# A change to a kernel

A Trainium2 kernel in Tile. Each change is traced through the code before it is run; then its result is given, and at the end why.

## The inputs

From the reference program:

~~~python
D_MODEL = 2048
BATCH = 1
SEQ = 1024
DEPTH = 1
D_MIX = D_MODEL
SB_HEADS = 8
SB_HEAD_DIM = 128
SB_WIDTH = SB_HEADS * SB_HEAD_DIM
DF_HEADS = 8
DF_QK_DIM = 64
DF_V_DIM = 2 * DF_QK_DIM
DF_WIDTH = DF_HEADS * DF_V_DIM
ROPE_DIM = DF_QK_DIM // 4
ROPE_THETA = 500000.0
PLE_DIM = 256
Q_BLOCK = 128
NORM_EPS = 1e-6
SUBLN_EPS = 1e-5
LAMBDA_STD = 0.1
IN_SIZES = (SB_WIDTH, SB_WIDTH, SB_WIDTH, SB_WIDTH,
            DF_HEADS * 2 * DF_QK_DIM, DF_HEADS * 2 * DF_QK_DIM,
            DF_WIDTH, DF_WIDTH)
IN_COLS = sum(IN_SIZES)
kernel_name = "hybrid_stickbreak_diffattn_ple"
_drawn_inputs = setup_inputs
def setup_inputs(seed: int = 0) -> dict:
    key = jax.random.key(seed)
    ks = jax.random.split(key, 16)
    f32 = jnp.float32
    nrm = lambda k, shape, scale: jax.random.normal(k, shape, f32) * scale
    return {
        "x": nrm(ks[0], (BATCH, SEQ, D_MODEL), 1.0),
        "p": nrm(ks[1], (DEPTH, BATCH, SEQ, PLE_DIM), 1.0),
        "norm_mix_g": 1.0 + nrm(ks[2], (DEPTH, D_MODEL), 0.02),
        "w_in": nrm(ks[3], (DEPTH, D_MODEL, IN_COLS), D_MODEL ** -0.5),
        "lambda_q1": nrm(ks[4], (DEPTH, DF_QK_DIM), LAMBDA_STD),
        "lambda_k1": nrm(ks[5], (DEPTH, DF_QK_DIM), LAMBDA_STD),
        "lambda_q2": nrm(ks[6], (DEPTH, DF_QK_DIM), LAMBDA_STD),
        "lambda_k2": nrm(ks[7], (DEPTH, DF_QK_DIM), LAMBDA_STD),
        "subln_g": 1.0 + nrm(ks[8], (DEPTH, DF_V_DIM), 0.02),
        "w_out": nrm(ks[9], (DEPTH, D_MIX, D_MODEL), D_MIX ** -0.5),
        "norm_ple_g": 1.0 + nrm(ks[10], (DEPTH, D_MODEL), 0.02),
        "w_ple_gate": nrm(ks[11], (DEPTH, D_MODEL, D_MODEL), D_MODEL ** -0.5),
        "w_ple_proj": nrm(ks[12], (DEPTH, PLE_DIM, D_MODEL), PLE_DIM ** -0.5),
        "norm_final_g": 1.0 + nrm(ks[13], (D_MODEL,), 0.02),
    }
def setup_inputs(seed=0):
    import zlib
    import numpy as np
    out = dict(_drawn_inputs(seed))
    spreads = {}
    factors = {'norm_mix_g': 3.93,
     'lambda_k1': 6.312,
     'lambda_q2': 6.707,
     'subln_g': 69.371,
     'norm_ple_g': 200.0,
     'norm_final_g': 21.283,
     'p': 3.172,
     'w_ple_gate': 4.517,
     'w_ple_proj': 3.175}
    for name, (base, spread) in spreads.items():
        noise = np.random.default_rng([zlib.crc32(name.encode()), seed]).standard_normal(out[name].shape)
        drawn = base * np.exp(spread * noise) if base else spread * noise
        out[name] = __import__('jax').numpy.asarray(drawn.astype(out[name].dtype))
    for name, factor in factors.items():
        out[name] = (out[name] * factor).astype(out[name].dtype)
    return out
~~~

## The kernel

This version passes the check below. Lines that stand in the diff are not repeated here, as marked.

~~~python
import math
from contextlib import ExitStack
import numpy as np
import concourse.bass as bass
import concourse.tile as tile
from concourse import mybir
from concourse import bacc as _bacc
from concourse.bass_utils import run_bass_kernel_spmd
F32 = mybir.dt.float32
F32R = mybir.dt.float32r
BF16 = mybir.dt.bfloat16
AF = mybir.ActivationFunctionType
ALU = mybir.AluOpType
AX = mybir.AxisListType
P = 128
D = 2048
S = 1024
HALF = 512
NK = D // P
H = 8
SB_SCALE = 128.0 ** -0.5
DF_SCALE = 64.0 ** -0.5
EPS = 1e-6
SUB_EPS = 1e-5
LAM0 = 0.8 - 0.6 * math.exp(0.0)
NEG = -1.0e30
def build(nc, tc, ap):
    with ExitStack() as ctx:
        _body(ctx, nc, tc, ap)
def _body(ctx, nc, tc, ap):
# ... lines 31 to 364 stand in the diff
    a["gvec"] = c(np.stack([g.reshape(NK, P).T for g in (norm_mix_g[0], norm_ple_g[0], norm_final_g)], axis=1))
    a["subg"] = c(subln_g.reshape(P, 1))
    a["lamv"] = c(np.broadcast_to(np.stack([lambda_q1[0], lambda_k1[0], lambda_q2[0], lambda_k2[0]])[None], (P, 4, 64)))
    a["ident"] = np.eye(P, dtype=np.float32)
    bf = mybir.dt.np(BF16)
    a["identb"] = np.eye(P, dtype=np.float32).astype(bf)
    i = np.arange(P)
    m = np.zeros((P, 2, P), np.float32)
    m[:, 0, :] = np.where(i[None, :] > i[:, None], 0.0, NEG)
    m[:, 1, :] = np.where(i[None, :] >= i[:, None], 0.0, NEG)
    a["masks"] = m.astype(bf)
    pos = np.arange(S - 1, -1, -1, dtype=np.float32)
    inv = (np.float32(500000.0) ** (-np.arange(0, 16, 2, dtype=np.float32) / np.float32(16))).astype(np.float32)
    ang = (pos[:, None] * inv[None, :]).astype(np.float32)
    co, si = np.cos(ang).T, np.sin(ang).T
    rope = np.zeros((2, P, S), np.float32)
    rope[0] = 1.0
    for b in (0, 64):
        rope[0, b:b + 8] = co
# ... lines 384 to 390 stand in the diff
    nc = _bacc.Bacc("TRN2", target_bir_lowering=False, num_devices=1)
    aps = {k: nc.dram_tensor(k, v.shape, mybir.dt.from_np(v.dtype), kind="ExternalInput").ap() for k, v in arrays.items()}
    aps["out"] = nc.dram_tensor("out_0_dram", (D, S), F32, kind="ExternalOutput").ap()
    with tile.TileContext(nc) as tc:
        build(nc, tc, aps)
    if not nc.is_finalized():
        nc.finalize()
    r = run_bass_kernel_spmd(nc, [arrays], core_ids=[0])
    o = np.asarray(r.results[0]["out_0_dram"]).reshape(D, S)
    return np.ascontiguousarray(o[:, ::-1].T)[None]
~~~

## The check

Each version is built for the chip and then run in the instruction-level simulator with its race detector on. The run must end, and the outputs must be finite and agree with the reference within bounds. A version can fail by a data race, a semaphore race, a deadlock, NaN or inf, wrong values, a read of memory that it has not written, or a refusal by the build. The simulator fills memory that was never written with NaN and refuses most reads of bytes that still belong to an earlier tile. Tile gives a tile its slot at its first write; tiles of one tag take their slots in the order in which the code first writes them, while other ready work may be reordered; a deadlock over slots is found when the kernel is built.

## Change 1, to the kernel above

~~~diff
--- before.py
+++ after.py
@@ -31,334 +31,403 @@
     PSUM = bass.MemoryType.PSUM
     const = ctx.enter_context(tc.tile_pool(name="const", bufs=1))
     xp = ctx.enter_context(tc.tile_pool(name="xp", bufs=1))
-    wp = ctx.enter_context(tc.tile_pool(name="wp", bufs=3))
-    ev = ctx.enter_context(tc.tile_pool(name="ev", bufs=2))
-    pp = ctx.enter_context(tc.tile_pool(name="pp", bufs=2, space=PSUM))
+    wp = ctx.enter_context(tc.tile_pool(name="wp", bufs=2))
+    ev = ctx.enter_context(tc.tile_pool(name="ev", bufs=1))
+    pp = ctx.enter_context(tc.tile_pool(name="pp", bufs=1, space=PSUM))
     dram = ctx.enter_context(tc.tile_pool(name="dram", bufs=1, space=bass.MemoryType.DRAM))
+    V, G, A, T = nc.vector, nc.gpsimd, nc.scalar, nc.tensor
     def cload(name, shape, dt=F32):
         t = const.tile(shape, dt, name=name, tag=name)
         nc.sync.dma_start(t, ap[name])
         return t
+    lastw = [None]
+    def load(dst, src):
+        if lastw[0] is None:
+            return nc.sync.dma_start(dst, src)
+        with tc.issue_after(lastw[0].ins):
+            return nc.sync.dma_start(dst, src)
+    def f32t(name, n=HALF):
+        return ev.tile([P, n], F32, name=name, tag="f32", bufs=4)
     gvec = cload("gvec", [P, 3, NK])
     subg_raw = cload("subg", [P, 1])
     ident = cload("ident", [P, P])
     identb = cload("identb", [P, P], BF16)
     masks = cload("masks", [P, 2, P], BF16)
-    onesd = const.tile([P, P], F32, name="onesd", tag="onesd")
-    nc.gpsimd.memset(onesd, 1.0 / D)
-    onesh = const.tile([P, P], F32, name="onesh", tag="onesh")
-    nc.gpsimd.memset(onesh, 1.0 / P)
+    ones = const.tile([P, P], F32, name="ones", tag="ones")
+    G.memset(ones, 1.0 / P)
     eps6 = const.tile([P, 1], F32, name="eps6", tag="eps6")
-    nc.gpsimd.memset(eps6, EPS)
+    G.memset(eps6, EPS)
     eps5 = const.tile([P, 1], F32, name="eps5", tag="eps5")
-    nc.gpsimd.memset(eps5, SUB_EPS)
+    G.memset(eps5, SUB_EPS)
     subg = const.tile([P, 1], F32, name="subg2", tag="subg2")
-    nc.vector.tensor_scalar(subg, subg_raw, 1.0 - LAM0, None, op0=ALU.mult)
-    lamv = cload("lamv", [P, 4, 64])
-    lprod = const.tile([P, 2, 64], F32, name="lprod", tag="lprod")
-    nc.vector.tensor_tensor(lprod, lamv[:, 0::2, :], lamv[:, 1::2, :], op=ALU.mult)
+    V.tensor_scalar(subg, subg_raw, 1.0 - LAM0, None, op0=ALU.mult)
+    lamv = f32t("lamv").rearrange("p (a b) -> p a b", a=8)[:, 0:4, :]
+    nc.sync.dma_start(lamv, ap["lamv"])
+    lprod = f32t("lprod").rearrange("p (a b) -> p a b", a=8)[:, 0:2, :]
+    V.tensor_tensor(lprod, lamv[:, 0::2, :], lamv[:, 1::2, :], op=ALU.mult)
     lsum = const.tile([P, 2], F32, name="lsum", tag="lsum")
-    nc.vector.reduce_sum(lsum, lprod, axis=AX.X)
-    nc.scalar.activation(lsum, lsum, AF.Exp)
+    V.reduce_sum(lsum, lprod, axis=AX.X)
+    A.activation(lsum, lsum, AF.Exp)
     lam = const.tile([P, 1], F32, name="lam", tag="lam")
-    nc.vector.tensor_tensor(lam, lsum[:, 0:1], lsum[:, 1:2], op=ALU.subtract)
-    nc.vector.tensor_scalar(lam, lam, LAM0, None, op0=ALU.add)
-    def rstd_from(ms, eps_t, eps, out, n):
-        nc.scalar.activation(out, ms, AF.Ln, bias=eps_t[:, 0:1])
-        nc.scalar.activation(out, out, AF.Exp, scale=-0.5)
-        t = ev.tile([P, n], F32, name="nt", tag="f32")
-        nc.gpsimd.tensor_tensor(t, out, out, op=ALU.mult)
-        nc.vector.scalar_tensor_tensor(t, ms, eps, t, op0=ALU.add, op1=ALU.mult)
-        nc.vector.tensor_scalar(t, t, -0.5, 1.5, op0=ALU.mult, op1=ALU.add)
-        nc.gpsimd.tensor_tensor(out, out, t, op=ALU.mult)
+    V.tensor_tensor(lam, lsum[:, 0:1], lsum[:, 1:2], op=ALU.subtract)
+    V.tensor_scalar(lam, lam, LAM0, None, op0=ALU.add)
+    def rstd_from(ms, scale, eps_t, eps, out, n):
+        A.activation(out, ms, AF.Ln, bias=eps_t[:, 0:1], scale=scale)
+        A.activation(out, out, AF.Exp, scale=-0.5)
+        t = f32t("nt", n)
+        G.tensor_tensor(t, out, out, op=ALU.mult)
+        V.scalar_tensor_tensor(t, ms, eps / scale, t, op0=ALU.add, op1=ALU.mult)
+        V.tensor_scalar(t, t, -0.5 * scale, 1.5, op0=ALU.mult, op1=ALU.add)
+        G.tensor_tensor(out, out, t, op=ALU.mult)
     class SumSq:
-        def __init__(self, n):
-            self.acc = ev.tile([P, HALF], F32, name=f"ssq{n}", tag="ssq", bufs=1)
+        def __init__(self):
+            self.acc = ev.tile([P, HALF], F32, name="ssq", tag="ssq")
             self.first = True
         def add(self, t):
             if self.first:
-                nc.scalar.activation(self.acc, t, AF.Square)
+                A.activation(self.acc, t, AF.Square)
                 self.first = False
             else:
-                s = ev.tile([P, HALF], F32, name="sq", tag="f32")
-                nc.scalar.activation(s, t, AF.Square)
-                nc.gpsimd.tensor_tensor(self.acc, self.acc, s, op=ALU.add)
+                s = f32t("sq")
+                A.activation(s, t, AF.Square)
+                G.tensor_tensor(self.acc, self.acc, s, op=ALU.add)
         def rstd(self, tag):
-            ps = pp.tile([P, HALF], F32, name="ssps", tag="t")
-            nc.tensor.matmul(ps, onesd, self.acc, start=True, stop=True)
-            out = ev.tile([P, HALF], F32, name="rstd", tag=tag, bufs=1)
-            rstd_from(ps, eps6, EPS, out, HALF)
+            ps = pp.tile([P, HALF], F32, name="ssps", tag="tp")
+            T.matmul(ps, ones, self.acc, start=True, stop=True)
+            out = f32t("rstd2") if tag is None else ev.tile([P, HALF], F32, name="rstd", tag=tag)
+            rstd_from(ps, 1.0 / NK, eps6, EPS, out, HALF)
             return out
-    def split_scaled(kt, src, gcol):
-        h = xp.tile([P, HALF], F32R, name=f"xh{kt}", tag=f"xh{kt}")
-        l = xp.tile([P, HALF], F32R, name=f"xl{kt}", tag=f"xl{kt}")
-        if gcol is None:
-            nc.scalar.copy(h, src)
-            nc.vector.tensor_tensor(l, src, h.bitcast(F32), op=ALU.subtract)
-        else:
-            nc.scalar.activation(h, src, AF.Copy, scale=gcol)
-            nc.vector.scalar_tensor_tensor(l, src, gcol, h.bitcast(F32), op0=ALU.mult, op1=ALU.subtract)
+    PROD = ((0, 0), (2, 2), (5, 5), (4, 4), (3, 3), (6, 1), (1, 6))
+    def x_forms(pool, j, raw, g1=None, g2=None):
+        f0 = raw.rearrange("p a (b n) -> p (a b) n", b=2)
+        if g1 is not None:
+            V.tensor_scalar(raw[:, 0, :], raw[:, 0, :], g1, None, op0=ALU.mult)
+            V.tensor_scalar(raw[:, 1, :], raw[:, 1, :], g2, None, op0=ALU.mult)
+        f1 = pool.tile([P, 4, 256], F32, name="f1", tag="st")
+        G.tensor_tensor(f1[:, 0, :], f0[:, 0, :], f0[:, 2, :], op=ALU.add)
+        G.tensor_tensor(f1[:, 1, :], f0[:, 0, :], f0[:, 1, :], op=ALU.subtract)
+        V.tensor_tensor(f1[:, 2, :], f1[:, 0, :], f0[:, 1, :], op=ALU.subtract)
+        V.tensor_tensor(f1[:, 3, :], f0[:, 3, :], f1[:, 2, :], op=ALU.subtract)
+        h = xp.tile([P, 7, 256], F32R, name=f"xh{j}", tag=f"xh{j}")
+        l = xp.tile([P, 7, 256], F32R, name=f"xl{j}", tag=f"xl{j}")
+        A.copy(h[:, 0:3, :], f0[:, 1:4, :])
+        V.tensor_tensor(l[:, 0:3, :], f0[:, 1:4, :], h[:, 0:3, :].bitcast(F32), op=ALU.subtract)
+        A.copy(h[:, 3:7, :], f1)
+        V.tensor_tensor(l[:, 3:7, :], f1, h[:, 3:7, :].bitcast(F32), op=ALU.subtract)
         return h, l
-    def unit(wsrc, X):
-        acc = [pp.tile([P, HALF], F32, name=f"acc{c}", tag="acc") for c in range(2)]
-        for pc in range(4):
-            raw = wp.tile([P, 2, 2, 2, P], F32, name="wraw", tag="wraw")
-            nc.sync.dma_start(raw, wsrc[pc])
-            hi = wp.tile([P, 2, 2, 2, P], F32R, name="whi", tag="whi")
-            lo = wp.tile([P, 2, 2, 2, P], F32R, name="wlo", tag="wlo")
-            nc.scalar.copy(hi, raw)
-            nc.vector.tensor_tensor(lo, raw, hi.bitcast(F32), op=ALU.subtract)
-            for k2 in range(2):
-                for kh in range(2):
-                    xh, xl = X[pc * 2 + k2 + 8 * kh]
-                    first = pc == 0 and k2 == 0 and kh == 0
-                    last = pc == 3 and k2 == 1 and kh == 1
-                    for c in range(2):
-                        nc.tensor.matmul(acc[c], hi[:, k2, kh, c, :], xh, start=first, stop=False)
-                        nc.tensor.matmul(acc[c], hi[:, k2, kh, c, :], xl, start=False, stop=False)
-                        nc.tensor.matmul(acc[c], lo[:, k2, kh, c, :], xh, start=False, stop=last)
-        return acc
+    def unit(wsrc, X, emit, filler=None, a0b=1):
+        acc = [pp.tile([P, 2, 256], F32, name=f"acc{i}", tag=f"acc{i}", bufs=a0b if i == 0 else 1) for i in range(4)]
+        for j in range(8):
+            w = wp.tile([P, 8, P], F32, name="w", tag="w", bufs=3)
+            lastw[0] = nc.sync.dma_start(w[:, 0:4, :], wsrc[j])
+            G.tensor_tensor(w[:, 4:6, :], w[:, 0, None, :].broadcast_to([P, 2, P]), w[:, 1:3, :], op=ALU.subtract)
+            G.tensor_tensor(w[:, 6, :], w[:, 1, :], w[:, 5, :], op=ALU.subtract)
+            G.tensor_tensor(w[:, 7, :], w[:, 6, :], w[:, 3, :], op=ALU.subtract)
+            wh = wp.tile([P, 7, P], F32R, name="wh", tag="wh")
+            wl = wp.tile([P, 7, P], F32R, name="wl", tag="wl")
+            A.copy(wh, w[:, 1:8, :])
+            V.tensor_tensor(wl, w[:, 1:8, :], wh.bitcast(F32), op=ALU.subtract)
+            xh, xl = X[j]
+            for n, (xi, wi) in enumerate(PROD):
+                o = acc[n // 2][:, n % 2, :]
+                st = j == 0 and n % 2 == 0
+                sp = j == 7
+                T.matmul(o, wh[:, wi, :], xh[:, xi, :], start=st, stop=False, skip_group_check=True)
+                T.matmul(o, wh[:, wi, :], xl[:, xi, :], start=False, stop=False, skip_group_check=True)
+                T.matmul(o, wl[:, wi, :], xh[:, xi, :], start=False, stop=sp, skip_group_check=True)
+            if filler is not None:
+                filler()
+        p1, p2 = acc[0][:, 0, :], acc[0][:, 1, :]
+        p6, p7 = acc[1][:, 0, :], acc[1][:, 1, :]
+        p5, p3 = acc[2][:, 0, :], acc[2][:, 1, :]
+        p4 = acc[3][:, 0, :]
+        f0 = f32t("f0")
+        f1 = f32t("f1")
+        u2 = ev.tile([P, 256], F32, name="u2", tag="u2")
+        u3 = ev.tile([P, 256], F32, name="u3", tag="u3")
+        with tc.high_priority():
+            A.copy(u2, p1)
+            V.tensor_tensor(f0[:, 256:], u2, p2, op=ALU.add)
+            V.tensor_tensor(u2, u2, p6, op=ALU.add)
+            V.tensor_tensor(u3, u2, p7, op=ALU.add)
+            V.tensor_tensor(u2, u2, p5, op=ALU.add)
+            V.tensor_tensor(f1[:, 256:], u2, p3, op=ALU.add)
+            V.tensor_tensor(f1[:, 0:256], u3, p5, op=ALU.add)
+            V.tensor_tensor(f0[:, 0:256], u3, p4, op=ALU.subtract)
+        emit(f0, f1)
     mixed_d = dram.tile([2, NK, P, HALF], F32, name="mixed_d", tag="mixed_d")
     k_d = dram.tile([2 * H, 2, P, HALF], F32R, name="k_d", tag="k_d")
     v_d = dram.tile([2 * H, 2, P, HALF], F32R, name="v_d", tag="v_d")
-    with tc.tile_pool(name="at", bufs=2) as at:
+    def attention(at, half, hd, qh, ql, K, VV, sg, steps):
+        sb = hd < H
+        nkey = HALF * len(K)
+        nb = nkey // P
+        def scores(r0, rb):
+            z = pp.tile([P, S], F32, name="z", tag="z")
+            rs = slice(rb * P, rb * P + P)
+            for ki, (kh_, kl_) in enumerate(K):
+                c0 = min(rb * P, HALF - 256) if ki == 0 else 0
+                o = z[:, ki * HALF + c0:(ki + 1) * HALF]
+                T.matmul(o, qh[r0, rs], kh_[r0, c0:], start=True, stop=False)
+                T.matmul(o, qh[r0, rs], kl_[r0, c0:], start=False, stop=False)
+                T.matmul(o, ql[r0, rs], kh_[r0, c0:], start=False, stop=(ki == 1))
+                if ki == 0:
+                    T.matmul(z[:, rs], identb, masks[:, 0 if sb else 1, :], start=False, stop=True)
+            return z
+        for pr in range(2):
+            ws = []
+            for rb in (2 * pr, 2 * pr + 1):
+                off = rb * P
+                vw = slice(off, nkey)
+                if sb:
+                    z = scores(slice(0, P), rb)
+                    pt = at.tile([P, S], F32, name="pt", tag="bt", bufs=3)
+                    bt = at.tile([P, S], F32, name="bt", tag="bt", bufs=3)
+                    st = at.tile([P, S], F32, name="st", tag="st")
+                    A.activation(pt[:, vw], z[:, vw], AF.Sigmoid, scale=-SB_SCALE)
+                    A.activation(bt[:, vw], z[:, vw], AF.Sigmoid, scale=SB_SCALE)
+                    G.tensor_scalar(st[:, off:off + 1], pt[:, off:off + 1], 0.0, 1.0, op0=ALU.mult, op1=ALU.add)
+                    V.tensor_tensor_scan(st[:, off + 1:nkey], pt[:, off:nkey - 1], pt[:, off:nkey - 1], initial=1.0, op0=ALU.mult, op1=ALU.bypass)
+                    G.tensor_tensor(bt[:, vw], st[:, vw], bt[:, vw], op=ALU.mult)
+                    ws.append(bt)
+                else:
+                    e = []
+                    r = []
+                    for c in range(2):
+                        z = scores(slice(64 * c, 64 * c + 64), rb)
+                        mx = at.tile([P, 1], F32, name="mx", tag="mx", bufs=8)
+                        V.reduce_max(mx, z[:, vw], axis=AX.X)
+                        V.tensor_scalar(mx, mx, -DF_SCALE, None, op0=ALU.mult)
+                        et = at.tile([P, S], F32, name="et", tag="bt", bufs=3)
+                        l = at.tile([P, 1], F32, name="l", tag="l", bufs=8)
+                        A.activation(et[:, vw], z[:, vw], AF.Exp, bias=mx[:, 0:1], scale=DF_SCALE, accum_out=l)
+                        V.reciprocal(l, l)
+                        e.append(et)
+                        r.append(l)
+                    V.tensor_tensor(r[1], r[1], lam, op=ALU.mult)
+                    G.tensor_scalar(e[1][:, vw], e[1][:, vw], r[1][:, 0:1], 0.0, op0=ALU.mult, op1=ALU.add)
+                    V.scalar_tensor_tensor(e[0][:, vw], e[0][:, vw], r[0][:, 0:1], e[1][:, vw], op0=ALU.mult, op1=ALU.subtract)
+                    ws.append(e[0])
+                yield
+            av = pp.tile([P, 2 * P], F32, name="av", tag="av")
+            for g0 in range(2 * pr, nb, 2):
+                tp = pp.tile([P, 2, 2, P], F32, name="tp", tag="tp")
+                wh = at.tile([P, 2, 2, P], F32R, name="awh", tag="awh", bufs=2)
+                wl = at.tile([P, 2, 2, P], F32R, name="awl", tag="awl", bufs=2)
+                for j in range(2):
+                    for b in range(2):
+                        if g0 + j < 2 * pr + b:
+                            continue
+                        T.transpose(tp[:, j, b, :], ws[b][:, (g0 + j) * P:(g0 + j + 1) * P], ident)
+                if g0 == 2 * pr:
+                    parts = [(slice(0, 1), slice(0, 1)), (slice(1, 2), slice(0, 2))]
+                    V.tensor_scalar(wh[:, 0, 1, :], tp[:, 1, 1, :], 0.0, None, op0=ALU.mult)
+                    V.tensor_scalar(wl[:, 0, 1, :], tp[:, 1, 1, :], 0.0, None, op0=ALU.mult)
+                else:
+                    parts = [(slice(0, 2), slice(0, 2))]
+                for a, b in parts:
+                    A.copy(wh[:, a, b, :], tp[:, a, b, :])
+                    V.tensor_tensor(wl[:, a, b, :], tp[:, a, b, :], wh[:, a, b, :].bitcast(F32), op=ALU.subtract)
+                for j in range(2):
+                    blk = g0 + j
+                    vh_, vl_ = VV[blk // 4]
+                    first = blk == 2 * pr
+                    last = blk == nb - 1
+                    whj = wh[:, j, :, :].rearrange("p a b -> p (a b)")
+                    wlj = wl[:, j, :, :].rearrange("p a b -> p (a b)")
+                    T.matmul(av, vh_[:, blk % 4, :], whj, start=first, stop=False)
+                    T.matmul(av, vl_[:, blk % 4, :], whj, start=False, stop=False)
+                    T.matmul(av, vh_[:, blk % 4, :], wlj, start=False, stop=last)
+                yield
+            ms_ = slice(pr * 2 * P, (pr + 1) * 2 * P)
+            if sb:
+                V.tensor_tensor(sg[:, ms_], av, sg[:, ms_], op=ALU.mult)
+            else:
+                sq = f32t("sqv", 2 * P)
+                A.activation(sq, av, AF.Square)
+                V.scalar_tensor_tensor(sg[:, ms_], av, subg[:, 0:1], sg[:, ms_], op0=ALU.mult, op1=ALU.mult)
+                msq = pp.tile([P, 2 * P], F32, name="msq", tag="tp")
+                T.matmul(msq, ones, sq, start=True, stop=True)
+                rs_ = f32t("rsub", 2 * P)
+                rstd_from(msq, 1.0, eps5, SUB_EPS, rs_, 2 * P)
+                G.tensor_tensor(sg[:, ms_], sg[:, ms_], rs_, op=ALU.mult)
+            yield
+        nc.sync.dma_start(mixed_d[half, hd], sg)
+    class Filler:
+        def __init__(self):
+            self.g = None
+            self.n = 1
+        def set(self, g, n):
+            self.flush()
+            self.g, self.n = g, n
+        def __call__(self):
+            if self.g is not None:
+                for _ in range(self.n):
+                    if next(self.g, 1):
+                        self.g = None
+                        return
+        def flush(self):
+            if self.g is not None:
+                for _ in self.g:
+                    pass
+                self.g = None
+    fill = Filler()
+    with tc.tile_pool(name="at", bufs=1) as at:
         for half in (1, 0):
             tsl = slice(half * HALF, half * HALF + HALF)
             X = []
-            ss = SumSq(half)
-            for i in range(NK):
-                kt = (i // 2) + 8 * (i % 2)
-                xt = ev.tile([P, HALF], F32, name="xt", tag="xt")
-                nc.sync.dma_start(xt, ap["xT"][kt * P:(kt + 1) * P, tsl])
-                X.append((kt, split_scaled(kt, xt, gvec[:, 0, kt:kt + 1])))
-                ss.add(xt)
-            X = dict(X)
+            ss = SumSq()
+            for j in range(8):
+                raw = at.tile([P, 2, HALF], F32, name="raw", tag="bt", bufs=3)
+                for i in range(2):
+                    kt = j + 8 * i
+                    load(raw[:, i, :], ap["xT"][kt * P:(kt + 1) * P, tsl])
+                    ss.add(raw[:, i, :])
+                X.append(x_forms(at, j, raw, gvec[:, 0, j:j + 1], gvec[:, 0, j + 8:j + 9]))
             rstd = ss.rstd("rstd")
-            cosT = at.tile([P, HALF], F32, name="cosT", tag="cosT", bufs=1)
-            sinT = at.tile([P, HALF], F32, name="sinT", tag="sinT", bufs=1)
-            nc.sync.dma_start(cosT, ap["rope"][0, :, tsl])
-            nc.sync.dma_start(sinT, ap["rope"][1, :, tsl])
             for hd in range(2 * H):
                 sb = hd < H
                 wsrc = ap["w_in"][hd]
-                acc = unit(wsrc[0], X)
-                qk = []
-                for c, nm in ((0, "q"), (1, "k")):
-                    f = ev.tile([P, HALF], F32, name=nm + "f", tag="f32")
-                    nc.vector.tensor_tensor(f, acc[c], rstd, op=ALU.mult)
-                    if not sb:
-                        sw = ev.tile([P, HALF], F32, name="sw", tag="sw", bufs=1)
-                        nc.vector.stream_shuffle(sw, f, [i + 8 if i < 8 else i - 8 if i < 16 else i for i in range(32)])
-                        nc.gpsimd.tensor_tensor(sw, sw, sinT, op=ALU.mult)
-                        nc.gpsimd.tensor_tensor(f, f, cosT, op=ALU.mult)
-                        nc.gpsimd.tensor_tensor(f, f, sw, op=ALU.add)
-                    hi = at.tile([P, HALF], F32R, name=nm + "h", tag=nm + "h")
-                    lo = at.tile([P, HALF], F32R, name=nm + "l", tag=nm + "l")
-                    nc.scalar.copy(hi, f)
-                    nc.vector.tensor_tensor(lo, f, hi.bitcast(F32), op=ALU.subtract)
-                    qk.append((hi, lo))
-                (qh, ql), ko = qk
-                acc = unit(wsrc[1], X)
-                vf = ev.tile([P, HALF], F32, name="vf", tag="f32")
-                nc.vector.tensor_tensor(vf, acc[0], rstd, op=ALU.mult)
-                sg = at.tile([P, HALF], F32, name="sg", tag="sg")
-                gf = ev.tile([P, HALF], F32, name="gf", tag="f32")
-                nc.vector.tensor_tensor(gf, acc[1], rstd, op=ALU.mult)
-                if sb:
-                    nc.scalar.activation(sg, gf, AF.Sigmoid)
-                else:
-                    nc.scalar.activation(sg, gf, AF.Exp, scale=-1.0)
-                    nc.scalar.activation(sg, sg, AF.Ln, bias=1.0)
-                    nc.scalar.activation(sg, sg, AF.Exp, scale=-1.0)
-                nc.gpsimd.tensor_tensor(sg, sg, gf, op=ALU.mult)
-                vps = pp.tile([P, 4, P], F32, name="vps", tag="t")
-                for j in range(4):
-                    nc.tensor.transpose(vps[:, j, :], vf[:, j * P:(j + 1) * P], ident)
-                vh = at.tile([P, 4, P], F32R, name="vh", tag="vh")
-                vl = at.tile([P, 4, P], F32R, name="vl", tag="vl")
-                nc.scalar.copy(vh, vps)
-                nc.vector.tensor_tensor(vl, vps, vh.bitcast(F32), op=ALU.subtract)
+                st = {}
+                if hd == H:
+                    cs = at.tile([P, 2, HALF], F32, name="cs", tag="st")
+                    load(cs, ap["rope"][:, :, tsl])
+                def emit_vg(f0, f1):
+                    V.tensor_tensor(f0, f0, rstd, op=ALU.mult)
+                    V.tensor_tensor(f1, f1, rstd, op=ALU.mult)
+                    sg = at.tile([P, HALF], F32, name="sg", tag="sg", bufs=2)
+                    if sb:
+                        A.activation(sg, f1, AF.Sigmoid)
+                    else:
+                        A.activation(sg, f1, AF.Exp, scale=-1.0)
+                        A.activation(sg, sg, AF.Ln, bias=1.0)
+                        A.activation(sg, sg, AF.Exp, scale=-1.0)
+                    G.tensor_tensor(sg, sg, f1, op=ALU.mult)
+                    vps = pp.tile([P, 4, P], F32, name="vps", tag="tp")
+                    for j in range(4):
+                        T.transpose(vps[:, j, :], f0[:, j * P:(j + 1) * P], ident)
+                    vh = at.tile([P, 4, P], F32R, name="vh", tag="vh", bufs=2)
+                    vl = at.tile([P, 4, P], F32R, name="vl", tag="vl", bufs=2)
+                    A.copy(vh, vps)
+                    V.tensor_tensor(vl, vps, vh.bitcast(F32), op=ALU.subtract)
+                    st["sg"], st["v"] = sg, (vh, vl)
+                def emit_qk(f0, f1):
+                    out = []
+                    for f, nm in ((f0, "q"), (f1, "k")):
+                        V.tensor_tensor(f, f, rstd, op=ALU.mult)
+                        if not sb:
+                            sw = f32t("sw")
+                            V.stream_shuffle(sw, f, [i + 8 if i < 8 else i - 8 if i < 16 else i for i in range(32)])
+                            G.tensor_tensor(sw, sw, cs[:, 1, :], op=ALU.mult)
+                            G.tensor_tensor(f, f, cs[:, 0, :], op=ALU.mult)
+                            G.tensor_tensor(f, f, sw, op=ALU.add)
+                        hi = at.tile([P, HALF], F32R, name=nm + "h", tag=nm + "h")
+                        lo = at.tile([P, HALF], F32R, name=nm + "l", tag=nm + "l")
+                        A.copy(hi, f)
+                        V.tensor_tensor(lo, f, hi.bitcast(F32), op=ALU.subtract)
+                        out.append((hi, lo))
+                    st["q"], st["k"] = out
+                unit(wsrc[1], X, emit_vg, fill)
+                unit(wsrc[0], X, emit_qk, fill)
+                fill.flush()
+                (qh, ql), ko = st["q"], st["k"]
+                vh, vl = st["v"]
                 if half == 1:
-                    nc.gpsimd.dma_start(k_d[hd, 0], ko[0])
-                    nc.gpsimd.dma_start(k_d[hd, 1], ko[1])
-                    nc.gpsimd.dma_start(v_d[hd, 0], vh.rearrange("p a b -> p (a b)"))
-                    nc.gpsimd.dma_start(v_d[hd, 1], vl.rearrange("p a b -> p (a b)"))
+                    for j in range(2):
+                        G.dma_start(k_d[hd, j], ko[j])
+                        G.dma_start(v_d[hd, j], st["v"][j].rearrange("p a b -> p (a b)"))
                     K = [ko]
-                    V = [(vh, vl)]
+                    VV = [st["v"]]
                 else:
                     k2 = []
                     v2 = []
                     for j in range(2):
                         t = at.tile([P, HALF], F32R, name=f"k2{j}", tag=f"k2{j}")
-                        nc.gpsimd.dma_start(t, k_d[hd, j])
+                        G.dma_start(t, k_d[hd, j])
                         k2.append(t)
                         t = at.tile([P, 4, P], F32R, name=f"v2{j}", tag=f"v2{j}")
-                        nc.gpsimd.dma_start(t.rearrange("p a b -> p (a b)"), v_d[hd, j])
+                        G.dma_start(t.rearrange("p a b -> p (a b)"), v_d[hd, j])
                         v2.append(t)
                     K = [ko, k2]
-                    V = [(vh, vl), v2]
-                nkey = HALF * len(K)
-                mix = at.tile([P, HALF], F32, name="mix", tag="mix")
-                def scores(r0, rb):
-                    z = pp.tile([P, S], F32, name="z", tag="z")
-                    rs = slice(rb * P, rb * P + P)
-                    for ki, (kh_, kl_) in enumerate(K):
-                        c0 = min(rb * P, HALF - 256) if ki == 0 else 0
-                        o = z[:, ki * HALF + c0:(ki + 1) * HALF]
-                        nc.tensor.matmul(o, qh[r0, rs], kh_[r0, c0:], start=True, stop=False)
-                        nc.tensor.matmul(o, qh[r0, rs], kl_[r0, c0:], start=False, stop=False)
-                        nc.tensor.matmul(o, ql[r0, rs], kh_[r0, c0:], start=False, stop=(ki == 1))
-                        if ki == 0:
-                            nc.tensor.matmul(z[:, rs], identb, masks[:, 0 if sb else 1, :], start=False, stop=True)
-                    return z
-                for pr in range(2):
-                    ws = []
-                    for rb in (2 * pr, 2 * pr + 1):
-                        off = rb * P
-                        vw = slice(off, nkey)
-                        if sb:
-                            z = scores(slice(0, P), rb)
-                            pt = at.tile([P, S], F32, name="pt", tag="pt")
-                            bt = at.tile([P, S], F32, name="bt", tag="bt", bufs=3)
-                            st = at.tile([P, S], F32, name="st", tag="st", bufs=1)
-                            nc.scalar.activation(pt[:, vw], z[:, vw], AF.Sigmoid, scale=-SB_SCALE)
-                            nc.scalar.activation(bt[:, vw], z[:, vw], AF.Sigmoid, scale=SB_SCALE)
-                            nc.gpsimd.memset(st[:, off:off + 1], 1.0)
-                            nc.vector.tensor_tensor_scan(st[:, off + 1:nkey], pt[:, off:nkey - 1], pt[:, off:nkey - 1], initial=1.0, op0=ALU.mult, op1=ALU.bypass)
-                            nc.gpsimd.tensor_tensor(bt[:, vw], st[:, vw], bt[:, vw], op=ALU.mult)
-                            ws.append(bt)
-                        else:
-                            e = []
-                            r = []
-                            for c in range(2):
-                                z = scores(slice(64 * c, 64 * c + 64), rb)
-                                mx = at.tile([P, 1], F32, name="mx", tag="mx", bufs=8)
-                                nc.vector.reduce_max(mx, z[:, vw], axis=AX.X)
-                                nc.vector.tensor_scalar(mx, mx, -DF_SCALE, None, op0=ALU.mult)
-                                et = at.tile([P, S], F32, name="et", tag="pt" if c else "bt", bufs=2 if c else 3)
-                                l = at.tile([P, 1], F32, name="l", tag="l", bufs=8)
-                                nc.scalar.activation(et[:, vw], z[:, vw], AF.Exp, bias=mx[:, 0:1], scale=DF_SCALE, accum_out=l)
-                                nc.vector.reciprocal(l, l)
-                                e.append(et)
-                                r.append(l)
-                            nc.vector.tensor_tensor(r[1], r[1], lam, op=ALU.mult)
-                            nc.gpsimd.tensor_scalar(e[1][:, vw], e[1][:, vw], r[1][:, 0:1], 0.0, op0=ALU.mult, op1=ALU.add)
-                            nc.vector.scalar_tensor_tensor(e[0][:, vw], e[0][:, vw], r[0][:, 0:1], e[1][:, vw], op0=ALU.mult, op1=ALU.subtract)
-                            ws.append(e[0])
-                    av = pp.tile([P, 2 * P], F32, name="av", tag="t")
-                    nb = nkey // P
-                    for g0 in range(2 * pr, nb, 2):
-                        tp = pp.tile([P, 2, 2, P], F32, name="tp", tag="t")
-                        wh = at.tile([P, 2, 2, P], F32R, name="wh", tag="wh")
-                        wl = at.tile([P, 2, 2, P], F32R, name="wl", tag="wl")
-                        for j in range(2):
-                            for b in range(2):
-                                if g0 + j < 2 * pr + b:
-                                    continue
-                                nc.tensor.transpose(tp[:, j, b, :], ws[b][:, (g0 + j) * P:(g0 + j + 1) * P], ident)
-                        if g0 == 2 * pr:
-                            parts = [(slice(0, 1), slice(0, 1)), (slice(1, 2), slice(0, 2))]
-                            nc.vector.memset(wh[:, 0, 1, :].bitcast(F32), 0.0)
-                            nc.vector.memset(wl[:, 0, 1, :].bitcast(F32), 0.0)
-                        else:
-                            parts = [(slice(0, 2), slice(0, 2))]
-                        for a, b in parts:
-                            nc.scalar.copy(wh[:, a, b, :], tp[:, a, b, :])
-                            nc.vector.tensor_tensor(wl[:, a, b, :], tp[:, a, b, :], wh[:, a, b, :].bitcast(F32), op=ALU.subtract)
-                        for j in range(2):
-                            blk = g0 + j
-                            vh_, vl_ = V[blk // 4]
-                            first = blk == 2 * pr
-                            last = blk == nb - 1
-                            whj = wh[:, j, :, :].rearrange("p a b -> p (a b)")
-                            wlj = wl[:, j, :, :].rearrange("p a b -> p (a b)")
-                            nc.tensor.matmul(av, vh_[:, blk % 4, :], whj, start=first, stop=False)
-                            nc.tensor.matmul(av, vl_[:, blk % 4, :], whj, start=False, stop=False)
-                            nc.tensor.matmul(av, vh_[:, blk % 4, :], wlj, start=False, stop=last)
-                    ms_ = slice(pr * 2 * P, (pr + 1) * 2 * P)
-                    if sb:
-                        nc.vector.tensor_tensor(mix[:, ms_], av, sg[:, ms_], op=ALU.mult)
-                    else:
-                        sq = ev.tile([P, 2 * P], F32, name="sqv", tag="f32")
-                        nc.scalar.activation(sq, av, AF.Square)
-                        nc.vector.scalar_tensor_tensor(mix[:, ms_], av, subg[:, 0:1], sg[:, ms_], op0=ALU.mult, op1=ALU.mult)
-                        msq = pp.tile([P, 2 * P], F32, name="msq", tag="t")
-                        nc.tensor.matmul(msq, onesh, sq, start=True, stop=True)
-                        rs_ = ev.tile([P, 2 * P], F32, name="rsub", tag="rsub")
-                        rstd_from(msq, eps5, SUB_EPS, rs_, 2 * P)
-                        nc.gpsimd.tensor_tensor(mix[:, ms_], mix[:, ms_], rs_, op=ALU.mult)
-                nc.gpsimd.dma_start(mixed_d[half, hd], mix)
+                    VV = [st["v"], v2]
+                fill.set(attention(at, half, hd, qh, ql, K, VV, st["sg"], None), 1)
+        fill.flush()
     with tc.tile_pool(name="cp", bufs=1) as cp:
         for half in (1, 0):
             tsl = slice(half * HALF, half * HALF + HALF)
-            X = {}
-            for i in range(NK):
-                kt = (i // 2) + 8 * (i % 2)
-                mt = ev.tile([P, HALF], F32, name="mt", tag="xt")
-                nc.sync.dma_start(mt, mixed_d[half, kt])
-                X[kt] = split_scaled(kt, mt, None)
+            X = []
+            for j in range(8):
+                raw = cp.tile([P, 2, HALF], F32, name="rawm", tag="bt", bufs=2)
+                for i in range(2):
+                    load(raw[:, i, :], mixed_d[half, j + 8 * i])
+                X.append(x_forms(cp, j, raw))
             h = {}
-            ss = SumSq(2 + half)
+            ss = SumSq()
             pt = []
             for k in range(2):
-                praw = ev.tile([P, HALF], F32, name="praw", tag="xt")
-                nc.sync.dma_start(praw, ap["pT"][k * P:(k + 1) * P, tsl])
+                praw = f32t("praw")
+                load(praw, ap["pT"][k * P:(k + 1) * P, tsl])
                 ph = cp.tile([P, HALF], F32R, name=f"ph{k}", tag=f"ph{k}")
                 pl = cp.tile([P, HALF], F32R, name=f"pl{k}", tag=f"pl{k}")
-                nc.scalar.copy(ph, praw)
-                nc.vector.tensor_tensor(pl, praw, ph.bitcast(F32), op=ALU.subtract)
+                A.copy(ph, praw)
+                V.tensor_tensor(pl, praw, ph.bitcast(F32), op=ALU.subtract)
                 pt.append((ph, pl))
             for u in range(8):
-                acc = unit(ap["w_out"][u], X)
-                for c in range(2):
-                    ch = u + 8 * c
-                    xt = ev.tile([P, HALF], F32, name="xres", tag="xt")
-                    nc.gpsimd.dma_start(xt, ap["xT"][ch * P:(ch + 1) * P, tsl])
-                    h[ch] = cp.tile([P, HALF], F32, name=f"h{ch}", tag=f"h{ch}")
-                    nc.vector.tensor_tensor(h[ch], acc[c], xt, op=ALU.add)
-                    ss.add(h[ch])
+                def emit_h(*f):
+                    for c in range(2):
+                        ch = u + 8 * c
+                        h[ch] = cp.tile([P, HALF], F32, name=f"h{ch}", tag=f"h{ch}")
+                        load(h[ch], ap["xT"][ch * P:(ch + 1) * P, tsl])
+                        G.tensor_tensor(h[ch], h[ch], f[c], op=ALU.add)
+                        ss.add(h[ch])
+                unit(ap["w_out"][u], X, emit_h)
             rstd = ss.rstd("rstd")
-            X = {}
-            for i in range(NK):
-                kt = (i // 2) + 8 * (i % 2)
-                X[kt] = split_scaled(kt, h[kt], gvec[:, 1, kt:kt + 1])
-            ss = SumSq(4 + half)
+            X = []
+            for j in range(8):
+                raw = cp.tile([P, 2, HALF], F32, name="rawh", tag="bt", bufs=2)
+                for i in range(2):
+                    A.activation(raw[:, i, :], h[j + 8 * i], AF.Copy, scale=gvec[:, 1, j + 8 * i:j + 8 * i + 1])
+                X.append(x_forms(cp, j, raw))
+            ss = SumSq()
             for u in range(8):
-                wr = wp.tile([P, 2, 2, P], F32, name="pw", tag="wraw")
-                nc.gpsimd.dma_start(wr, ap["w_pp"][u])
-                wh = wp.tile([P, 2, 2, P], F32R, name="pwh", tag="whi")
-                wl = wp.tile([P, 2, 2, P], F32R, name="pwl", tag="wlo")
-                nc.scalar.copy(wh, wr)
-                nc.vector.tensor_tensor(wl, wr, wh.bitcast(F32), op=ALU.subtract)
+                wr = wp.tile([P, 2, 2, P], F32, name="pw", tag="w", bufs=3)
+                load(wr, ap["w_pp"][u])
+                wh = wp.tile([P, 2, 2, P], F32R, name="pwh", tag="wh")
+                wl = wp.tile([P, 2, 2, P], F32R, name="pwl", tag="wl")
+                A.copy(wh, wr)
+                V.tensor_tensor(wl, wr, wh.bitcast(F32), op=ALU.subtract)
                 ple = pp.tile([P, 2, HALF], F32, name="ple", tag="z")
                 for c in range(2):
                     for k in range(2):
-                        nc.tensor.matmul(ple[:, c, :], wh[:, k, c, :], pt[k][0], start=k == 0, stop=False)
-                        nc.tensor.matmul(ple[:, c, :], wh[:, k, c, :], pt[k][1], start=False, stop=False)
-                        nc.tensor.matmul(ple[:, c, :], wl[:, k, c, :], pt[k][0], start=False, stop=k == 1)
-                acc = unit(ap["w_gate"][u], X)
-                for c in range(2):
-                    ch = u + 8 * c
-                    gt = ev.tile([P, HALF], F32, name="gt", tag="f32")
-                    nc.vector.tensor_tensor(gt, acc[c], rstd, op=ALU.mult)
-                    nc.scalar.activation(gt, gt, AF.Sigmoid)
-                    nc.vector.tensor_tensor(gt, gt, ple[:, c, :], op=ALU.mult)
-                    nc.gpsimd.tensor_tensor(h[ch], h[ch], gt, op=ALU.add)
-                    ss.add(h[ch])
-            rstd2 = ss.rstd("rstd2")
+                        T.matmul(ple[:, c, :], wh[:, k, c, :], pt[k][0], start=k == 0, stop=False)
+                        T.matmul(ple[:, c, :], wh[:, k, c, :], pt[k][1], start=False, stop=False)
+                        T.matmul(ple[:, c, :], wl[:, k, c, :], pt[k][0], start=False, stop=k == 1)
+                def emit_g(*f):
+                    for c in range(2):
+                        ch = u + 8 * c
+                        gt = f[c]
+                        V.tensor_tensor(gt, gt, rstd, op=ALU.mult)
+                        A.activation(gt, gt, AF.Sigmoid)
+                        V.tensor_tensor(gt, gt, ple[:, c, :], op=ALU.mult)
+                        G.tensor_tensor(h[ch], h[ch], gt, op=ALU.add)
+                        ss.add(h[ch])
+                unit(ap["w_gate"][u], X, emit_g)
+            rstd2 = ss.rstd(None)
             for ch in range(NK):
-                ot = ev.tile([P, HALF], F32, name="ot", tag="xt")
-                nc.vector.scalar_tensor_tensor(ot, h[ch], gvec[:, 2, ch:ch + 1], rstd2, op0=ALU.mult, op1=ALU.mult)
-                nc.gpsimd.dma_start(ap["out"][ch * P:(ch + 1) * P, tsl], ot)
+                ot = f32t("ot")
+                V.scalar_tensor_tensor(ot, h[ch], gvec[:, 2, ch:ch + 1], rstd2, op0=ALU.mult, op1=ALU.mult)
+                nc.sync.dma_start(ap["out"][ch * P:(ch + 1) * P, tsl], ot)
 def _layout(x, p, norm_mix_g, w_in, lambda_q1, lambda_k1, lambda_q2, lambda_k2, subln_g,
             w_out, norm_ple_g, w_ple_gate, w_ple_proj, norm_final_g):
     c = np.ascontiguousarray
+    def blocks(w):
+        return c(np.stack([w[..., 0, 1, :], w[..., 0, 0, :], w[..., 1, 1, :], w[..., 1, 0, :]], axis=-2))
     def wsq(w):
-        return c(w[0].reshape(2, 4, 2, P, 2, 8, P).transpose(5, 1, 3, 2, 0, 4, 6))
+        return blocks(w[0].reshape(2, 8, P, 2, 8, P).transpose(4, 1, 2, 0, 3, 5))
     a = {}
     a["xT"] = c(x[0].T[:, ::-1])
     a["pT"] = c(p[0, 0].T[:, ::-1])
-    a["w_in"] = c(w_in[0].reshape(2, 4, 2, P, 2, 2, 2, 8, P).transpose(4, 7, 5, 1, 3, 2, 0, 6, 8).reshape(16, 2, 4, P, 2, 2, 2, P))
+    a["w_in"] = blocks(w_in[0].reshape(2, 8, P, 2, 2, 2, 8, P).transpose(3, 6, 4, 1, 2, 0, 5, 7).reshape(16, 2, 8, P, 2, 2, P))
     a["w_out"] = wsq(w_out)
     a["w_gate"] = wsq(w_ple_gate)
     a["w_pp"] = c(w_ple_proj[0].reshape(2, P, 2, 8, P).transpose(3, 1, 0, 2, 4))
@@ -384,7 +453,7 @@
         rope[0, b + 8:b + 16] = co
         rope[1, b:b + 8] = -si
         rope[1, b + 8:b + 16] = si
-    a["rope"] = rope
+    a["rope"] = c(rope.transpose(1, 0, 2))
     return a
 def kernel(**inputs):
     arrays = _layout(**{k: np.asarray(v) for k, v in inputs.items()})
~~~

### Trace

1. Hunks in order.
- Pools: `wp` goes to 2 buffers; `ev` and `pp` go to 1.
- `load` puts an `issue_after` edge on sync DMAs, and `f32t` shares tag `f32` over 4 slots.
- `onesd` and `onesh` become one `ones` of 1/P, and `rstd_from` takes `scale`.
- `split_scaled` becomes `x_forms`, with tag `st` from the passed pool and 16 `xh`/`xl` tiles of [P,7,256].
- `unit` becomes a seven-product scheme over `acc0..3`, with an `emit` callback and a `filler`.
- Attention becomes a generator driven by `Filler`. `at` has bufs=1, and tags `bt` (3), `st`, `sg`, `vh`, `qh` are shared.
- `cs` replaces `cosT`/`sinT`, in tag `st`.
- The cp phase, `_layout` and `rope` are rearranged.

2. PSUM banks. Each acc tile is 2×256×4 = 2 KiB, giving four banks. `z` is 4 KiB, two banks. `tp` is one and `av` is one. The total is 8 of 8, so it fits.

3. SBUF bytes per partition.
- xp: 8×2×7168 = 114688.
- wp: 3×4096 + 4×3584 = 26624.
- ev: 4×2048 + 2048 + 2048 + 1024 + 1024 = 14336.
- const: 192+512+256+512+512 plus six small tiles, about 2176 if each of those takes 32 bytes.
- at: bt 12288, st 4096, mx and l 512, sg 4096, vh/vl 8192, qh/ql/kh/kl 8192, k2/v2 8192, awh/awl 8192 = 53760.

The sum is 211584, against about 208 KiB. It fits by about 1200 bytes. The cp pool is 8192+4096+8192+32768 = 53248, which is smaller. Space does not refuse it.

4. Accumulate flags. `st = j == 0 and n % 2 == 0` starts only the left half of each bank. For acc0, n=0 starts on columns 0..255 and clears the bank's bits. Then n=1 with start=False finds clear bits at 256..511 and overwrites, which is the first idiom the Trainium skill's PSUM page allows for two groups in one bank. For n=6, acc3 starts by itself. Later j accumulate everywhere. Sound.

5. Are the seven products right? Take the layout `blocks`: w0=A21, w1=A11, w2=A22, w3=A12 (output half, k half). The code forms w5=A21−A22, w6=A11−A21+A22 and w7=w6−A12. The x forms 3..6 are x00+x10, x00−x01, x00+x10−x01, and x11 minus that. `f0[:, 256:]` = A11·x01 + A12·x11, correct. `f1[:, 256:]` = p1+p6+p5+p3: the x00 coefficient is A11−A21+A22+A21−A11−A22 = 0, x01 gives A21, x11 gives A22. `f0[:, 0:256]` = p1+p6+p7−p4: x00 gives A11, x10 gives A12. The algebra holds. `eps / scale` and `-0.5 * scale` keep the Newton step consistent with ms·scale+eps.

6. Do the filler counts suffice? With `nb=4`, pr 0 yields 2+2+1 and pr 1 yields 2+1+1, 9 in all. With nb=8 the counts are 7+6 = 13. Two units call the filler 16 times before `emit_qk`, so the earlier head's reads of single-buffered `qh` are all written in the code before the new `qh`. `next(self.g, 1)` returns None on a yield and 1 at the end, so the generator stops cleanly.

7. Tag `bt`, 3 slots. Stick-breaking: pt, bt0, pt1, then bt1 in the slot that pt leaves once its scan has run. Diff heads: e00, e01 (released), e10, e11. Each needs at most three live tiles, so the tag closes provided each pt can be consumed.

8. Tag `f32`, 4 slots. `f0`, `f1`, `sw`, `sw` in a diff `emit_qk` fill it exactly, and the attention tail needs `sqv`, `rsub`, `nt`, written with no yield between. No cycle from this tag alone.

9. Tag `st`, one slot, as neither `f1`, `cs` nor the scan tile passes `bufs` and the pool is `tc.tile_pool(name="at", bufs=1)`. Who writes it, in order, about head 8? At the end of hd=7, `fill.set(attention(at, half, hd, ...), 1)` only stores the generator; its body has not run. At hd=8:
`cs = at.tile([P, 2, HALF], F32, name="cs", tag="st")`
`load(cs, ap["rope"][:, :, tsl])`
So cs takes the slot. Next, `unit(wsrc[1], X, emit_vg, fill)` calls the filler, which starts the attention of head 7. Its `sb = hd < H` is True, as 7 < 8, so it makes
`st = at.tile([P, S], F32, name="st", tag="st")`
and writes `st[:, off:off + 1]` with G. That first write comes after cs in the code, hence needs cs released.

10. When is cs released? Its readers are `cs[:, 1, :]` and `cs[:, 0, :]` in `emit_qk` for hd=8 to 15, one tile made only `if hd == H`. Release needs head 15's reads. Can those be reached while head 7's st waits, by reordering? Head 7's pt waits for its scan into st, so `bt` slots are held by pt, bt0 and pt1, and bt1 is blocked. Head 8's `et` comes behind bt1 in tag `bt` and is blocked too. So head 8's later score matmuls, which need the slot of `z` freed by those Exps, cannot read `qh`, and `qh`, with one slot, is not freed. Head 9's `emit_qk` may read cs, yet its `A.copy(hi, f)` waits for that slot, so f0 and f1 keep two `f32` slots. Head 10's fold tiles then cannot all pass, and its own `hi` is queued behind head 9's. Head 15's reads of cs are never reached.

11. So the circle is: head 7's st → release of cs → head 15's `emit_qk` → `qh` of heads 8 to 14 → head 8's `et` → head 7's bt1/pt → head 7's st. No flush stands between `load(cs, ...)` and the filler's first call: `fill.flush()` stands only after both units. It does not hinge on timing, since order within the tag is that of the code.

12. Remaining places. In cp, `ple` takes tag `z` through `unit(ap["w_gate"][u], X, emit_g)` without a filler, so it frees in `emit_g`. Half 0's `raw` and `f1` tiles are written before head 15's attention starts, so they close. `rope` as [P,2,S] matches the cs load. `lprod` reads only `lamv` bytes that the DMA filled. G's compute operands are all SBUF.

13. Weighing: arithmetic, banks and space hold, the last narrowly. The one-slot `st` tag, held by `cs` over eight heads while the pending head 7 needs it for its scan, is a certain cycle on every schedule, and it should be found while slots are assigned at the build. The forecast is a deadlock.

Verdict before the run: it deadlocks (chance of passing: 4 in 100).

### Result

The version deadlocked.

~~~text
DeadlockException: Deadlock detected!
Tile v20_12860 (needed by I-12861, InstDMACopy from kernel.py::349) is waiting for a slot of tag 'v20' (without tag= or offset=, a tile's tag is its name) of pool 'at' (bufs=1); all of that tag's slots are held by v20_12136.
Tile v21_12864 (needed by I-12865, InstDMACopy from kernel.py::349) is waiting for a slot of tag 'v21' (without tag= or offset=, a tile's tag is its name) of pool 'at' (bufs=1); all of that tag's slots are held by v21_12140.
Tile k20_12858 (needed by I-12859, InstDMACopy from kernel.py::346) is waiting for a slot of tag 'k20' (without tag= or offset=, a tile's tag is its name) of pool 'at' (bufs=1); all of that tag's slots are held by k20_12134.
Tile k21_12862 (needed by I-12863, InstDMACopy from kernel.py::346) is waiting for a slot of tag 'k21' (without tag= or offset=, a tile's tag is its name) of pool 'at' (bufs=1); all of that tag's slots are held by k21_12138.
Tile st_5410 (needed by I-5413, InstTensorScalarPtr from kernel.py::189) is waiting for a slot of tag 'st' (without tag= or offset=, a tile's tag is its name) of pool 'at' (bufs=1); all of that tag's slots are held by cs_5367.
Tile bt_5452 (needed by I-5455, InstActivation from kernel.py::188) is waiting for a slot of tag 'bt' (without tag= or offset=, a tile's tag is its name) of pool 'at' (bufs=3); all of that tag's slots are held by bt_5409, pt_5408, pt_5451.
Tile z_5614 (needed by I-5615, InstMatmult from kernel.py::171) is waiting for a slot of tag 'z' (without tag= or offset=, a tile's tag is its name) of pool 'pp' (bufs=1); all of that tag's slots are held by z_5446.
Tile qh_6011 (needed by I-6013, InstTensorCopy from kernel.py::326) is waiting for a slot of tag 'qh' (without tag= or offset=, a tile's tag is its name) of pool 'at' (bufs=1); all of that tag's slots are held by qh_5354.
[cut]
~~~

## Trying a fix

Steps 9 to 11 found it: `st_5410` waits for tag `st`, held by `cs_5367`, and `bt_5452`, `z_5614` and `qh_6011` wait behind it; the list is cut. Head 7's scans must precede `cs` in the code. A separate slot needs 4096 bytes, step 3 leaves about 1200.

~~~diff
--- before.py
+++ after.py
@@ -291,4 +291,5 @@
                 st = {}
                 if hd == H:
+                    fill.flush()
                     cs = at.tile([P, 2, HALF], F32, name="cs", tag="st")
                     load(cs, ap["rope"][:, :, tsl])
~~~

With the flush, every scan tile of head 7 is written and read in the code before `cs`. Heads 8 to 15 make no scan tile, and half 0's `f1` follows head 15's reads of `cs`. Recounting `bt`, `f32`, `z` and `qh` in the new order finds no tag whose live tiles exceed its slots. No space is added; what remains is a race or a value fault that the deadlock hid. A pass is likely. Chance of passing: 83 in 100.

The patched version passed the check.

The run confirms that the one-slot deadlock is gone and that the check finds no second fault behind it; the patched version was not run on a chip. The patch cures the fault with `cs` still sharing tag `st`. It gives up an interleaving in the code in each half: head 7's attention is written out before head 8's units, whose filler calls then find no generator. The rest of the change stays, and no printed line shows another such place.

## Why change 1 failed

The deciding rule comes from the stated check: tiles of one tag are first written in code order. So a long-lived tile placed before a pending one in a one-slot tag blocks it for good if its own last readers depend on that pending one.

Before the change, `cosT` and `sinT` had tags of their own in pool `at`, and attention was written inline, so no earlier head's scan could be pending.

On a chip. The build stops while the instructions are being ordered, so no program exists and nothing reaches a chip.

The trace in hindsight. The forecast was right, and step 9 decided it: `cs` takes the only `st` slot before head 7's scan tile.

Step 10 is false about where the circle closes. "Head 9's `emit_qk` may read cs, yet its `A.copy(hi, f)` waits": the copy that waits is already head 8's, for `qh_6011`, because `qh_5354`, made before `cs_5367`, is head 7's. "the slot of `z` freed by those Exps": `z_5446` is held for head 7's own Sigmoid into `bt_5452`. Step 11's "`qh` of heads 8 to 14" should start at head 7.

The byte sum 211584, the eight banks, the yields 9 and 13 and the product algebra recount correctly. The failing run settles the doubt whether reordering could get past `st`: it cannot. The patched version's pass bears out step 13 on arithmetic, banks and space.

To carry over. When emission of a stage is deferred by a generator, list which tiles it will first write later, and check for each of their tags that the slots are not all held by tiles written earlier whose last readers depend on them.
